# A change to a kernel

A Trainium2 kernel in Tile for eight cores. Each change is traced through the code before it is run; then its result is given, and at the end why.

## The inputs

From the reference program:

~~~python
D_MODEL = 1024
BATCH = 1
SEQ = 512
DEPTH = 1
GLA_HEADS = 4
GLA_DK = D_MODEL // 8
GLA_DV = D_MODEL // 4
GLA_GATE_RANK = 16
GLA_TAU = 16.0
GLA_CHUNK = 64
GLA_K_WIDTH = GLA_HEADS * GLA_DK
GLA_V_WIDTH = GLA_HEADS * GLA_DV
ATT_GROUPS = ((128, 1), (512, 4), (2048, 16))
ATT_HEADS_PER_GROUP = 8
ATT_HEAD_DIM = 64
ATT_BLOCK = 128
ROT_DIM = ATT_HEAD_DIM // 4
ROPE_THETA = 500000.0
ATT_QKV_WIDTH = len(ATT_GROUPS) * ATT_HEADS_PER_GROUP * ATT_HEAD_DIM
ATT_OUT_WIDTH = ATT_HEADS_PER_GROUP * ATT_HEAD_DIM
IN_SPLIT_SIZES = (GLA_K_WIDTH, GLA_K_WIDTH, GLA_V_WIDTH, GLA_V_WIDTH, GLA_GATE_RANK,
                  ATT_QKV_WIDTH, ATT_QKV_WIDTH, ATT_QKV_WIDTH, D_MODEL, D_MODEL)
IN_WIDTH = sum(IN_SPLIT_SIZES)
N_EXPERTS = 32
TOP_K = 4
EXPERT_FF = D_MODEL
SWIGLU_LIMIT = 7.0
SWIGLU_ALPHA = 1.702
MOE_BLOCK = 128
EPS = 1e-5
kernel_name = 'hybrid_gla_dilated_attn_moe'
_drawn_inputs = setup_float32
def setup_float32(seed: int = 0) -> dict:
    key = jax.random.key(0)
    ks = jax.random.split(key, 17)
    def nrm(k, shape, scale):
        return jax.random.normal(k, shape, jnp.float32) * scale
    return {
        'x': nrm(ks[0], (BATCH, SEQ, D_MODEL), 1.0),
        'norm_mix_g': 1.0 + nrm(ks[1], (DEPTH, D_MODEL), 0.02),
        'w_in': nrm(ks[2], (DEPTH, D_MODEL, IN_WIDTH), D_MODEL ** -0.5),
        'gla_gate_up': nrm(ks[3], (DEPTH, GLA_GATE_RANK, GLA_K_WIDTH), GLA_GATE_RANK ** -0.5),
        'gla_gate_bias': nrm(ks[4], (DEPTH, GLA_K_WIDTH), 0.1),
        'gla_norm_g': 1.0 + nrm(ks[5], (DEPTH, GLA_DV), 0.02),
        'w_branch_gla': nrm(ks[6], (DEPTH, GLA_V_WIDTH, D_MODEL), GLA_V_WIDTH ** -0.5),
        'w_branch_att': nrm(ks[7], (DEPTH, ATT_OUT_WIDTH, D_MODEL), ATT_OUT_WIDTH ** -0.5),
        'w_mix_out': nrm(ks[8], (DEPTH, D_MODEL, D_MODEL), D_MODEL ** -0.5),
        'norm_ffn_g': 1.0 + nrm(ks[9], (DEPTH, D_MODEL), 0.02),
        'router_w': nrm(ks[10], (DEPTH, D_MODEL, N_EXPERTS), D_MODEL ** -0.5),
        'router_b': nrm(ks[11], (DEPTH, N_EXPERTS), 0.01),
        'expert_w_gate_up': nrm(ks[12], (DEPTH, N_EXPERTS, D_MODEL, 2 * EXPERT_FF), D_MODEL ** -0.5),
        'expert_b_gate_up': nrm(ks[13], (DEPTH, N_EXPERTS, 2 * EXPERT_FF), 0.01),
        'expert_w_down': nrm(ks[14], (DEPTH, N_EXPERTS, EXPERT_FF, D_MODEL), EXPERT_FF ** -0.5),
        'expert_b_down': nrm(ks[15], (DEPTH, N_EXPERTS, D_MODEL), 0.01),
        'norm_final_g': 1.0 + nrm(ks[16], (D_MODEL,), 0.02),
    }
def setup_float32(seed=0):
    import zlib
    import numpy as np
    out = dict(_drawn_inputs(seed))
    spreads = {}
    factors = {'expert_b_gate_up': 8.0, 'expert_b_down': 8.0, 'norm_final_g': 2.859}
    for name, (base, spread) in spreads.items():
        noise = np.random.default_rng([zlib.crc32(name.encode()), seed]).standard_normal(out[name].shape)
        drawn = base * np.exp(spread * noise) if base else spread * noise
        out[name] = jnp.asarray(drawn.astype(out[name].dtype))
    for name, factor in factors.items():
        out[name] = (out[name] * factor).astype(out[name].dtype)
    return out
def setup_inputs():
    return {k: jnp.asarray(v).astype(jnp.bfloat16) for k, v in setup_float32(0).items()}
~~~

## The kernel

This version passes the check below.

~~~python
import numpy as np
import ml_dtypes
from concourse import mybir
import concourse.bass as bass
BF = mybir.dt.bfloat16
F32 = mybir.dt.float32
FH = mybir.dt.float16
A = mybir.AluOpType
AF = mybir.ActivationFunctionType
RG = [list(range(8))]
EPS = 1e-5
CAP = 96
ALLC = ("core_a", "core_b", "hbm")
def input_shard_spec():
    return {
        "gla_gate_up": (None, None, ("core_a", "core_b")),
        "gla_gate_bias": (None, ("core_a", "core_b")),
        "gla_norm_g": (None, "hbm"),
        "w_branch_gla": (None, None, ALLC),
        "w_branch_att": (None, None, ALLC),
        "w_mix_out": (None, ALLC, None),
        "expert_w_gate_up": (None, ALLC, None, None),
        "expert_b_gate_up": (None, ALLC, None),
        "expert_w_down": (None, ALLC, None, None),
    }
def _tables():
    bf = ml_dtypes.bfloat16
    ident = np.eye(128, dtype=np.float32)
    ii = np.arange(128)
    NEG = -1e30
    q, k = ii[:, None], ii[None, :]
    g0 = np.concatenate([np.where(k >= q, 0.0, NEG), np.where(k <= q, 0.0, NEG)], 1)
    def dil(d):
        off = np.where((q - k) % d == 0, 0.0, NEG)
        dg = np.where(((q - k) % d == 0) & (k <= q), 0.0, NEG)
        return np.concatenate([off, off, off, dg], 1)
    masks = np.concatenate([g0, dil(4), dil(16)], 1)
    j, i = ii[:, None], ii[None, :]
    glam = ((j // 64 == i // 64) & (j <= i)).astype(np.float32)
    ustrict = (j < i).astype(np.float32)
    rot = np.zeros((128, 128), np.float32)
    for h in range(2):
        for m in range(8):
            rot[h * 64 + m + 8, h * 64 + m] = 1
            rot[h * 64 + m, h * 64 + m + 8] = 1
    cb = np.concatenate([rot, glam, ustrict, masks], 1).astype(bf)
    ident = ident.astype(bf)
    inv = 500000.0 ** (-np.arange(8, dtype=np.float32) * (2.0 / 16))
    ang = (np.arange(512, dtype=np.float32)[:, None] * inv[None, :]).astype(np.float32)
    c, s = np.cos(ang).T, np.sin(ang).T
    C = np.ones((64, 512), np.float32)
    S = np.zeros((64, 512), np.float32)
    C[0:8] = c
    C[8:16] = c
    S[0:8] = -s
    S[8:16] = s
    ct = np.tile(C, (2, 1)).astype(np.float16)
    st = np.tile(S, (2, 1)).astype(np.float32)
    return ident, cb, ct, st
def kernel(tc, ins, outs):
    nc = tc.nc
    out = outs[0]
    id_np, cb_np, ct_np, st_np = _tables()
    id_d = nc.inline_tensor(id_np, name="id_tab")
    cb_d = nc.inline_tensor(cb_np, name="cb_tab")
    ct_d = nc.inline_tensor(ct_np, name="ct_tab")
    st_d = nc.inline_tensor(st_np, name="st_tab")
    pid = nc.sync.partition_id()
    hid = pid // 2
    oth = nc.s_assert_within(pid + 1 - 2 * (pid - 2 * hid), 0, 7)
    w_in = ins["w_in"]
    def dma(o, i):
        return nc.sync.dma_start(out=o, in_=i)
    def tt(o, a, b, op, eng=None):
        return (eng or nc.vector).tensor_tensor(out=o, in0=a, in1=b, op=op)
    def ts(o, i, s1, op0, s2=None, op1=None, eng=None):
        kw = {} if op1 is None else dict(op1=op1)
        return (eng or nc.vector).tensor_scalar(out=o, in0=i, scalar1=s1, scalar2=s2, op0=op0, **kw)
    def stt(o, a, s, b, op0, op1, **kw):
        return nc.vector.scalar_tensor_tensor(out=o, in0=a, scalar=s, in1=b, op0=op0, op1=op1, **kw)
    def act(o, i, f, **kw):
        return nc.scalar.activation(out=o, in_=i, func=f, **kw)
    def mm(o, l, r, st, sp, **kw):
        return nc.tensor.matmul(o, lhsT=l, rhs=r, start=st, stop=sp, **kw)
    def exch(out_, in_, **kw):
        with tc.collective(replica_groups=RG, shared_outs=[out_], sems=1) as cc:
            (s,) = cc.sems
            inc = cc.remote_dma_broadcast_einops(out_, in_, remote_sem=s, **kw)
            cc.wait_inc(s, inc, acquire=[out_])
    import contextlib
    es = contextlib.ExitStack()
    with es:
        cst = es.enter_context(tc.sbuf_pool(name="cst", bufs=1))
        wp = es.enter_context(tc.sbuf_pool(name="wp", bufs=3))
        pe_cm = tc.sbuf_pool(name="pe", bufs=1)
        pe = pe_cm.__enter__()
        psa = es.enter_context(tc.psum_pool(name="psa", bufs=4))
        pool = [psa]
        def ps(shape=(128, 512), dt=F32):
            return pool[0].tile(list(shape), dt, tag="ps", name="ps")
        def bank(tag, bufs, esz):
            n = 2048 if tag == "t2" else {"b8": 8192, "b4": 4096, "t1": 1024}[tag]
            def f(shape, dt, name):
                return cst.tile(shape, dt, tag=tag, bufs=bufs, name=name)
            return f
        b8 = bank("b8", 2, 0)
        b4 = bank("b4", 4, 0)
        t2 = bank("t2", 5, 0)
        t1 = bank("t1", 3, 0)
        ones = cst.tile([128, 128], BF, name="ones")
        nc.vector.memset(ones[:], 1.0)
        xT = pe.tile([128, 8, 512], FH, name="xT")
        rmask = pe.tile([128, 512], BF, name="rmask")
        nc.vector.memset(rmask[:], 1.0)
        nc.vector.memset(rmask[:].rearrange("p (c i) -> p c i", i=64)[:, :, 0:1], 0.0)
        def warm(rhs, n):
            p = ps()
            for i in range(n):
                mm(p[:, 0:rhs.shape[-1]], ones[:], rhs, True, True)
        ident = cst.tile([128, 128], BF, name="ident")
        dma(ident[:], id_d[:])
        x_sb = pe.tile([128, 4, 1024], BF, name="x_sb", offset=0)
        for b in range(4):
            dma(x_sb[:, b, :], ins["x"][0, b * 128:(b + 1) * 128, :])
        vr = pe.tile([26, 128], BF, name="vr")
        dma(vr[0:8, :], ins["norm_mix_g"][0].rearrange("(k p) -> k p", p=128))
        dma(vr[8:16, :], ins["norm_ffn_g"][0].rearrange("(k p) -> k p", p=128))
        dma(vr[16:24, :], ins["norm_final_g"].rearrange("(k p) -> k p", p=128))
        dma(vr[24:25, :], ins["gla_gate_bias"][0:1, :])
        dma(vr[25:26, :], ins["gla_norm_g"][0:1, :])
        c128 = pid * 128
        c64 = pid * 64
        def wload(dst, off, n):
            dma(dst, w_in[0, :, bass.ds(off, n)].rearrange("(k p) n -> p k n", p=128))
        R1 = 16384
        wV = pe.tile([128, 8, 464], BF, name="wV", offset=R1)
        wA = [pe.tile([128, 8, 128], BF, name="wA%d" % i, offset=R1 + 7424 + 2048 * i) for i in range(8)]
        R2 = R1 + 7424 + 16384
        wload(wA[0][:, :, 0:64], c64 + 3088, 64)
        wload(wA[0][:, :, 64:128], c64 + 3600, 64)
        wload(wV[:, :, 448:464], 3072, 16)
        wload(wV[:, :, 192:320], c128 + 1024, 128)
        wload(wV[:, :, 320:448], oth * 128 + 1024, 128)
        for g in range(3):
            wload(wV[:, :, g * 64:(g + 1) * 64], c64 + (6160 + g * 512), 64)
        wload(wA[1][:, :, 0:64], c64 + 4624, 64)
        wload(wA[1][:, :, 64:128], c64 + 5136, 64)
        cb = cst.tile([128, 128], BF, name="ustr")
        rg = pe.tile([128, 256], BF, name="rg")
        dma(rg[:], cb_d[:, 0:256])
        rot, glam = rg[:, 0:128], rg[:, 128:256]
        ct = pe.tile([128, 512], FH, name="ct")
        dma(ct[:], ct_d[:])
        st = pe.tile([128, 512], F32, name="st")
        dma(st[:], st_d[:])
        wload(wA[2][:, :, 0:64], c64 + 4112, 64)
        wload(wA[2][:, :, 64:128], c64 + 5648, 64)
        gup = pe.tile([16, 128], BF, name="gup")
        dma(gup[:], ins["gla_gate_up"][0])
        wload(wA[3][:], hid * 128, 128)
        wload(wA[4][:], hid * 128 + 512, 128)
        masks = pe.tile([128, 1280], BF, name="masks")
        dma(masks[:], cb_d[:, 384:384 + 1280])
        mslice = lambda g, n: masks[:, {0: 256, 1: 768, 2: 1280}[g] - n:{0: 256, 1: 768, 2: 1280}[g]]
        wload(wA[5][:], c128 + 2048, 128)
        wload(wA[6][:], c128 + 7696, 128)
        wload(wA[7][:], c128 + 8720, 128)
        xo = pe.tile([64, 1024], BF, name="xo")
        dma(xo[:], ins["x"][0, bass.ds(c64, 64), :])
        wbg = t2([128, 8, 128], BF, "wbg")
        dma(wbg[:], ins["w_branch_gla"][0].rearrange("(s p) n -> p s n", p=128))
        wba = t2([64, 8, 128], BF, "wba")
        dma(wba[:], ins["w_branch_att"][0].rearrange("(s p) n -> p s n", p=64))
        wmix = t2([128, 1024], BF, "wmix")
        dma(wmix[:], ins["w_mix_out"][0])
        ustr = cb
        dma(ustr[:], cb_d[:, 256:384])
        rw_b = cst.tile([128, 8, 32], BF, name="rw_b")
        dma(rw_b[:], ins["router_w"][0].rearrange("(k p) n -> p k n", p=128))
        rb_b = cst.tile([64, 32], BF, name="rb_b")
        dma(rb_b[:], ins["router_b"][0:1, :].broadcast_to([64, 32]))
        bdn = cst.tile([32, 1024], BF, name="bdn")
        dma(bdn[:], ins["expert_b_down"][0])
        br = pe.tile([32, 256], BF, name="br")
        dma(br[:], ins["expert_b_gate_up"][0].rearrange("e (t n) -> (e t) n", n=256))
        def wsrc(e, i):
            return ins["expert_w_gate_up"][0, e, :, i * 1024:(i + 1) * 1024] if i < 2 else ins["expert_w_down"][0, e]
        def wtile(pool_, e, i, gate=None):
            t = pool_.tile([128, 8, 1024], BF, tag="w", name="w")
            src = wsrc(e, i)
            for q in range(4):
                if gate is not None:
                    nc.gpsimd.tensor_copy(t[0:1, 2 * q, 0:1], gate)
                dma(t[:, 2 * q:2 * q + 2], src[q * 256:(q + 1) * 256].rearrange("(k p) n -> p k n", p=128))
            return t
        wt = {}
        order = [(e, i) for e in range(4) for i in range(3)]
        for e, i in order[:3]:
            wt[e, i] = wtile(wp, e, i)
        identh = cst.tile([128, 128], FH, name="identh")
        mh1 = cst.tile([128, 1], F32, name="mh1")
        nc.vector.memset(mh1[:], -0.5)
        epst = cst.tile([128, 1], F32, name="epst")
        nc.vector.memset(epst[:], EPS)
        nc.scalar.preload_act_table_set("natural_log_exp_and_others")
        ssq = cst.tile([128, 4], F32, name="ssq")
        rss, xss, pts = [], [None] * 4, [None] * 4
        def x_sq(b):
            junk = pe.tile([128, 1024], BF, name="junk%d" % b, offset=12288 + 2048 * (b % 2))
            if b == 0:
                stt(junk[:], x_sb[:, b, :], 1.0, x_sb[:, b, :], A.mult, A.mult, accum_out=ssq[:, b:b + 1])
            else:
                act(junk[:], x_sb[:, b, :], AF.Square, accum_out=ssq[:, b:b + 1])
        def x_ts(b):
            rs = cst.tile([128, 1], F32, name="rs", bufs=4)
            ts(rs[:], ssq[:, b:b + 1], 1.0 / 1024, A.mult, EPS, A.add)
            nc.gpsimd.tensor_tensor(out=rs[:], in0=rs[:], in1=mh1[:], op=A.pow)
            rss.append(rs)
        def x_xs(b):
            xs = pe.tile([128, 1024], FH, name="xs%d" % b, offset=8192 + 2048 * (b % 2))
            ts(xs[:], x_sb[:, b, :], rss[b][:, 0:1], A.mult)
            p = ps(shape=(128, 1024), dt=FH)
            for k in range(8):
                nc.tensor.transpose(p[:, k * 128:(k + 1) * 128], xs[:, k * 128:(k + 1) * 128], identh[:])
            pts[b] = p
        def x_ev(b):
            pv = pts[b][:].rearrange("p (k j) -> p k j", k=8)
            tt(xT[:, 0:5, b * 128:(b + 1) * 128], pv[:, 0:5, :], gmix[:, 0:5].unsqueeze(2).broadcast_to([128, 5, 128]), A.mult)
            for k in range(5, 8):
                act(xT[:, k, b * 128:(b + 1) * 128], pv[:, k, :], AF.Copy, scale=gmix[:, k:k + 1])
        ET = mybir.EngineType
        with tc.manual_schedule(engines={ET.PE, ET.DVE, ET.Activation}):
            warm(rmask[:], 14)
            nc.vector.tensor_copy(identh[:], ident[:])
            for b in range(4):
                x_sq(b)
            p = ps(dt=BF)
            nc.tensor.transpose(p[:, 0:26], vr[:], ident[0:26, 0:26])
            vec = cst.tile([128, 26], F32, name="vec")
            gmix, gffn, gfin, gbias, gng = vec[:, 0:8], vec[:, 8:16], vec[:, 16:24], vec[:, 24:25], vec[:, 25:26]
            x_ts(0)
            x_ts(1)
            x_xs(0)
            nc.vector.tensor_copy(vec[:], p[:, 0:26])
            warm(rmask[:], 2)
            x_xs(1)
            x_ts(2)
            x_ev(0)
            warm(rmask[:], 2)
            x_xs(2)
            x_ts(3)
            x_ev(1)
            warm(rmask[:], 3)
            x_xs(3)
            x_ev(2)
            warm(rmask[:], 4)
            x_ev(3)
        def proj(t):
            p = ps()
            for k in range(8):
                mm(p[:], wA[t][:, k, :], xT[:, k, :], k == 0, k == 7)
            return p
        roped = [None] * 3
        lows = [None] * 3
        def rope_tile(t):
            p = proj(t)
            raw = pe.tile([128, 512], FH, name="raw", bufs=2)
            nc.scalar.copy(raw[:], p[:])
            p2 = ps()
            mm(p2[:], rot, raw[:], True, True)
            o = pe.tile([128, 512], FH, name="ro%d" % t)
            ta = pe.tile([128, 512], FH, name="ta")
            tt(o[:], raw[:], ct[:], A.mult, eng=nc.gpsimd)
            tt(ta[:], p2[:], st[:], A.mult)
            tt(o[:], o[:], ta[:], A.add)
            lo = pe.tile([64, 512], FH, name="lo%d" % t)
            nc.scalar.copy(lo[:], o[64:128, :])
            roped[t], lows[t] = o, lo
        rope_tile(0)
        avt = pe.tile([128, 4, 192], FH, name="avt")
        gvt = pe.tile([128, 4, 256], FH, name="gvt")
        glt = pe.tile([128, 4, 16], FH, name="glt")
        for b in range(4):
            p = ps()
            for k in range(8):
                mm(p[:, 0:464], xT[:, k, b * 128:(b + 1) * 128], wV[:, k, :], k == 0, k == 7)
            nc.vector.tensor_copy(glt[:, b, :], p[:, 448:464])
            nc.scalar.copy(avt[:, b, :], p[:, 0:192])
            nc.scalar.copy(gvt[:, b, :], p[:, 192:448])
        p = ps(dt=FH)
        for b in range(4):
            nc.tensor.transpose(p[0:16, b * 128:(b + 1) * 128], glt[:, b, :], identh[:])
        glrT = pe.tile([16, 512], FH, name="glrT", offset=12288)
        nc.vector.tensor_copy(glrT[:], p[0:16, :])
        zp = ps()
        mm(zp[:], gup[:], glrT[:], True, True)
        s32 = lambda name, i: pe.tile([128, 512], F32, name=name, offset=2048 * i)
        za, zm, bcs, e1, e2 = s32("za", 0), s32("zm", 1), s32("bcs", 2), s32("e1", 3), s32("e2", 4)
        act(za[:], zp[:], AF.Abs, bias=gbias)
        act(za[:], za[:], AF.Exp, scale=-1.0)
        act(za[:], za[:], AF.Ln, bias=1.0)
        ts(zm[:], zp[:], gbias, A.add, 0.0, A.min)
        tt(zm[:], zm[:], za[:], A.subtract)
        nc.vector.tensor_tensor_scan(out=bcs[:], data0=rmask[:], data1=zm[:], initial=0.0, op0=A.mult, op1=A.add)
        lnb = cst.tile([128, 1], F32, name="lnb")
        nc.vector.memset(lnb[:], float(np.log(128.0 ** -0.5)))
        dec = pe.tile([128, 8], F32, name="dec")
        act(e2[:], bcs[:], AF.Exp, scale=-1.0 / 16)
        act(dec[:], bcs[:].rearrange("p (c i) -> p c i", i=64)[:, :, 63], AF.Exp, scale=1.0 / 16)
        act(e1[:], bcs[:], AF.Exp, scale=1.0 / 16, bias=lnb[:, 0:1])
        rope_tile(1)
        rope_tile(2)
        qT = [roped[0][0:64, :], lows[0][:], roped[2][0:64, :]]
        kT = [roped[1][0:64, :], lows[1][:], lows[2][:]]
        qe = pe.tile([128, 512], BF, name="qe")
        ke = pe.tile([128, 512], BF, name="ke")
        kd = pe.tile([128, 512], BF, name="kd")
        ysa = pe.tile([64, 512], FH, name="ysa")
        oh = []
        def gla_k():
            p = proj(4)
            tt(ke[:], p[:], e2[:], A.mult)
            tt(kd[:].rearrange("p (c i) -> p c i", i=64), ke[:].rearrange("p (c i) -> p c i", i=64),
               dec[:].unsqueeze(2).broadcast_to([128, 8, 64]), A.mult)
            p = proj(3)
            tt(qe[:], p[:], e1[:], A.mult)
        def gla_state():
            p = ps(dt=BF)
            for b in range(4):
                nc.tensor.transpose(p[:, b * 128:(b + 1) * 128], kd[:, b * 128:(b + 1) * 128], ident[:])
            kdt = pe.tile([128, 4, 128], BF, name="kdt")
            nc.scalar.copy(kdt[:].rearrange("p b n -> p (b n)"), p[:])
            atp = ps()
            for b in range(4):
                s = slice(b * 128, (b + 1) * 128)
                mm(atp[:, s], ke[:, s], qe[:, s], True, True)
            at = pe.tile([128, 512], BF, name="at")
            tt(at[:].rearrange("p (b i) -> p b i", b=4), atp[:].rearrange("p (b i) -> p b i", b=4),
               glam.unsqueeze(1).broadcast_to([128, 4, 128]), A.mult)
            sprev = None
            up = [None, None]
            stb = pe.tile([128, 7, 256], BF, name="stb", offset=12288)
            for n in range(7):
                h0 = (n % 2) * 64
                if n % 4 < 2:
                    up[n % 2] = ps()
                pn = up[n % 2][:, (n % 4) // 2 * 256:(n % 4) // 2 * 256 + 256]
                mm(pn, kdt[h0:h0 + 64, n // 2, :], gvt[h0:h0 + 64, n // 2, :], True, True)
                stf = pe.tile([128, 256], F32, name="stf", bufs=2)
                if n == 0:
                    nc.vector.tensor_copy(stf[:], pn)
                else:
                    stt(stf[:], sprev[:], dec[:, n:n + 1], pn, A.mult, A.add)
                sprev = stf
                nc.gpsimd.tensor_copy(stb[:, n, :], stf[:])
            for half in range(2):
                p = ps()
                vs = slice(half * 128, half * 128 + 128)
                for b in range(4):
                    mm(p[:, b * 128:(b + 1) * 128], gvt[:, b, vs], at[:, b * 128:(b + 1) * 128], True, False, skip_group_check=True)
                    for n in (2 * b, 2 * b + 1):
                        if n > 0:
                            mm(p[:, n * 64:(n + 1) * 64], stb[:, n - 1, vs], qe[:, n * 64:(n + 1) * 64], False, n == 2 * b + 1, skip_group_check=True)
                oh.append(p)
        def sigm(o, z, tmp):
            ts(tmp, z, -80.0, A.max)
            act(tmp, tmp, AF.Exp, scale=-1.0)
            act(tmp, tmp, AF.Ln, bias=1.0)
            act(o, tmp, AF.Exp, scale=-1.0)
        s32b = lambda name: pe.tile([128, 512], F32, name=name, offset={"gz": 0, "gs": 2048, "rsd": 4096, "gt": 10240}[name])
        gs, gz = s32b("gs"), s32b("gz")
        def gla_gr():
            p = proj(5)
            ts(gz[:], p[:], gng, A.mult)
            sigm(gs[:], p[:], gs[:])
            tt(gz[:], gz[:], gs[:], A.mult)
        def gla_out():
            ssp = ps()
            for half in (1, 0):
                sq = pe.tile([128, 512], BF, name="sq%d" % half, offset=R1 + 5120 + 1024 * half)
                act(sq[:], oh[half][:], AF.Square)
                mm(ssp[:], ones[:], sq[:], half == 1, half == 0)
            rsd = s32b("rsd")
            act(rsd[:], ssp[:], AF.Ln, scale=1.0 / 256, bias=epst[:, 0:1])
            act(rsd[:], rsd[:], AF.Exp, scale=-0.5)
            tt(gz[:], gz[:], oh[0][:], A.mult)
            ysg = pe.tile([128, 512], FH, name="ysg")
            tt(ysg[:], gz[:], rsd[:], A.mult)
            yg_all = b8([128, 8, 512], FH, "yg_all")
            exch(yg_all[:], ysg[:], repeat="R p f -> S p R f")
            return yg_all
        def att(qb):
            nks = [min(qb + 1, 2), qb + 1, qb + 1]
            nblk = sum(nks)
            tot = nblk * 128
            parts = [[0, 1], [2]] if nblk > 8 else [[0, 1, 2]]
            mx = pe.tile([128, 8], F32, name="mx", bufs=2)
            pr = pe.tile([128, 1280], FH, name="pr%d" % qb, offset=R1 + 2560 * (qb % 2))
            done = []
            base = 0
            for pi, gs_ in enumerate(parts):
                sc = pool[0].tile([128, 1024], F32, tag="sc", bufs=2, name="sc")
                segs = []
                off = 0
                for g in gs_:
                    n = nks[g] * 128
                    a = off
                    while a < off + n:
                        e_ = min((a // 512 + 1) * 512, off + n)
                        segs.append((g, a, e_, a - off, n))
                        a = e_
                    off += n
                for g, a, e_, o, n in segs:
                    mm(sc[:, a:e_], ident[:], mslice(g, n)[:, o:o + e_ - a], a % 512 == 0, False, skip_group_check=True)
                for g, a, e_, o, n in segs:
                    k0 = (qb + 1) * 128 - n + o
                    mm(sc[:, a:e_], qT[g][:, qb * 128:(qb + 1) * 128], kT[g][:, k0:k0 + e_ - a], False, True, skip_group_check=True)
                nc.vector.tensor_reduce(out=mx[:, 4 * pi:4 * pi + 1], in_=sc[:, 0:off], axis=mybir.AxisListType.X, op=A.max)
                done.append((sc, off, base))
                base += off
            if len(parts) > 1:
                tt(mx[:, 0:1], mx[:, 0:1], mx[:, 4:5], A.max)
            ts(mx[:, 1:2], mx[:, 0:1], -0.125, A.mult)
            for pi, (sc, n, o) in enumerate(done):
                act(pr[:, o:o + n], sc[:, 0:n], AF.Exp, scale=0.125, bias=mx[:, 1:2], accum_out=mx[:, 2 + 3 * pi:3 + 3 * pi])
            if len(parts) > 1:
                tt(mx[:, 2:3], mx[:, 2:3], mx[:, 5:6], A.add)
            nc.vector.reciprocal(mx[:, 3:4], mx[:, 2:3])
            ts(pr[:, 0:tot], pr[:, 0:tot], mx[:, 3:4], A.mult)
            prT = pe.tile([128, 10, 128], FH, name="prT%d" % qb, offset=R1 + 7424 + 2560 * (qb % 2))
            for s0 in range(0, nblk, 5):
                m = min(5, nblk - s0)
                p = ps(shape=(128, 1024), dt=FH)
                for i in range(m):
                    nc.tensor.transpose(p[:, i * 128:(i + 1) * 128], pr[:, (s0 + i) * 128:(s0 + i + 1) * 128], identh[:])
                cp = nc.vector.tensor_copy if s0 else nc.scalar.copy
                cp(prT[:, s0:s0 + m, :].rearrange("p a b -> p (a b)"), p[:, 0:m * 128])
            blk = 0
            otp = ps()
            for g in range(3):
                for kb in range(qb + 1 - nks[g], qb + 1):
                    mm(otp[0:64, 0:128], avt[:, kb, g * 64:(g + 1) * 64], prT[:, blk, :], blk == 0, blk == nblk - 1)
                    blk += 1
            nc.scalar.copy(ysa[:, qb * 128:(qb + 1) * 128], otp[0:64, 0:128])
        sgs = []
        def gates():
            for t in (6, 7):
                p = proj(t)
                z = cst.tile([128, 512], FH, name="sg%d" % t)
                zt = s32b("gt")
                sigm(z[:], p[:], zt[:])
                sgs.append(z)
        gla_k()
        gla_gr()
        gla_state()
        att(3)
        att(2)
        yg_all = gla_out()
        gates()
        att(1)
        att(0)
        ya_all = b8([64, 8, 512], FH, "ya_all")
        exch(ya_all[:], ysa[:], repeat="R p f -> S p R f")
        p = ps(dt=BF)
        for k in range(8):
            nc.tensor.transpose(p[:, k * 64:(k + 1) * 64], xo[:, k * 128:(k + 1) * 128], ident[0:64, 0:64])
        xoT = t1([128, 512], BF, "xoT")
        nc.scalar.copy(xoT[:], p[:])
        p = ps(dt=BF)
        for two in range(2):
            nc.tensor.transpose(p[:, two * 32:two * 32 + 32], br[:, bass.ds(two, 128, step=2)], ident[0:32, 0:32])
        bgu = cst.tile([128, 2, 4, 8], F32, name="bgu")
        nc.vector.tensor_copy(bgu[:].rearrange("p a b c -> p (a b c)"), p[:, 0:64])
        rw = cst.tile([128, 8, 32], F32, name="rw")
        tt(rw[:], rw_b[:], gffn.unsqueeze(2).broadcast_to([128, 8, 32]), A.mult, eng=nc.gpsimd)
        rbf = cst.tile([64, 32], F32, name="rbf")
        nc.gpsimd.tensor_copy(rbf[:], rb_b[:])
        pe_cm.__exit__(None, None, None)
        wp2 = es.enter_context(tc.sbuf_pool(name="wp2", bufs=5, reuse_waits="tile"))
        pg = ps()
        for s in range(8):
            mm(pg[:], wbg[:, s, :], yg_all[:, s, :], s == 0, s == 7)
        mg = t2([128, 512], F32, "mg")
        tt(mg[:], pg[:], sgs[0][:], A.mult)
        pat = ps()
        for s in range(8):
            mm(pat[:], wba[:, s, :], ya_all[:, s, :], s == 0, s == 7)
        mgb = t1([128, 512], BF, "mgb")
        mga = cst.tile([128, 512], F32, name="mga")
        tt(mga[:], pat[:], sgs[1][:], A.mult)
        tt(mgb[:], mg[:], mga[:], A.add)
        rcv2 = []
        for hf in range(2):
            snd2 = b4([128, 8, 4, 64], BF, "snd2")
            for d in range(4):
                dt = hf * 4 + d
                p = ps()
                mm(p[:], wmix[:, dt * 128:(dt + 1) * 128], mgb[:], True, True)
                src = p[:].rearrange("p (r j) -> p r j", r=8)
                if dt % 2:
                    nc.vector.tensor_copy(snd2[:, :, d, :], src)
                else:
                    nc.scalar.copy(snd2[:, :, d, :], src)
            r_ = b4([128, 8, 256], BF, "rcv2")
            exch(r_[:], snd2[:].rearrange("p r d j -> p r (d j)"), rearrange="R p S f -> S p R f")
            rcv2.append(r_)
        warm(snd2[:].rearrange("p r d j -> p (r d j)")[:, 0:512], 4)
        wt[order[3]] = wtile(wp2, *order[3], gate=rcv2[1][0:1, 0, 0:1])
        hT = cst.tile([128, 512], F32, name="hT")
        hnTb = t1([128, 512], FH, "hnTb")
        sp_ = ps()
        lp = ps()
        for hf in range(2):
            s_ = slice(hf * 256, hf * 256 + 256)
            hp = ps()
            mm(hp[:, 0:256], ident[:], xoT[:, s_], True, False)
            for s in range(8):
                mm(hp[:, 0:256], ident[:], rcv2[hf][:, s, :], False, s == 7)
            nc.vector.tensor_copy(hT[:, s_], hp[:, 0:256])
            sq2 = cst.tile([128, 256], BF, name="sq2", bufs=2)
            act(sq2[:], hT[:, s_], AF.Square)
            nc.vector.tensor_copy(hnTb[:, s_], hT[:, s_])
            for k in range(4):
                mm(sp_[0:64, 0:1], sq2[:, k * 64:(k + 1) * 64], ones[:, 0:1], hf == 0 and k == 0, hf == 1 and k == 3)
            for k in range(4):
                kk = hf * 4 + k
                mm(lp[0:64, 0:32], hT[:, kk * 64:(kk + 1) * 64], rw[:, kk, :], kk == 0, kk == 7)
        def rstd_of(sp, nm_):
            r = cst.tile([64, 1], F32, name=nm_)
            ts(r[:], sp[0:64, 0:1], 1.0 / 1024, A.mult, EPS, A.add)
            nc.gpsimd.tensor_tensor(out=r[:], in0=r[:], in1=mh1[0:64, :], op=A.pow)
            return r
        r2 = rstd_of(sp_, "r2")
        p = ps(shape=(128, 1024), dt=FH)
        for k in range(8):
            nc.tensor.transpose(p[0:64, k * 128:(k + 1) * 128], hnTb[:, k * 64:(k + 1) * 64], identh[:])
        hnk = t2([64, 1024], FH, "hnk")
        act(hnk[:], p[0:64, :], AF.Copy, scale=r2[:, 0:1])
        lg = cst.tile([64, 32], F32, name="lg")
        stt(lg[:], lp[0:64, 0:32], r2[:, 0:1], rbf[:], A.mult, A.add)
        mx8 = cst.tile([64, 8], F32, name="mx8")
        nc.vector.max(out=mx8[:], in_=lg[:])
        nm = cst.tile([64, 1], F32, name="nm")
        ts(nm[:], mx8[:, 0:1], -1.0, A.mult)
        gex = cst.tile([64, 32], F32, name="gex")
        act(gex[:], lg[:], AF.Exp, bias=nm[:, 0:1])
        gsum = cst.tile([64, 2], F32, name="gsum")
        nc.vector.memset(mx8[:, 4:8], 3.0e38)
        lg2 = cst.tile([64, 32], F32, name="lg2")
        nc.vector.match_replace(out=lg2[:], in_to_replace=mx8[:], in_values=lg[:], imm_value=-3.0e38)
        msk = cst.tile([64, 32], F32, name="msk")
        tt(msk[:], lg2[:], lg[:], A.not_equal)
        stt(gex[:], gex[:], 1.0, msk[:], A.mult, A.mult, accum_out=gsum[:, 0:1])
        nc.vector.reciprocal(gsum[:, 1:2], gsum[:, 0:1])
        gd = cst.tile([64, 32], F32, name="gd")
        ts(gd[:], gex[:], gsum[:, 1:2], A.mult)
        ga = cst.tile([128, 4, 4], F32, name="ga")
        exch(ga[:], gd[:], rearrange="R (j p) (S e) -> S (R p) j e", sizes=dict(j=4, p=16))
        warm(hnTb[:], 16)
        hn_all = cst.tile([128, 4, 1024], FH, name="hn_all")
        exch(hn_all[:], hnk[:], repeat="R (j p) f -> S (R p) j f", sizes=dict(j=4, p=16))
        for n_ in range(4, 8):
            wt[order[n_]] = wtile(wp2, *order[n_], gate=hn_all[0:1, 0, 0:1])
        gdb = cst.tile([64, 32], BF, name="gdb")
        nc.vector.tensor_copy(gdb[:], gd[:])
        p = ps(dt=BF)
        nc.tensor.transpose(p[0:32, 0:64], gdb[:], ident[0:64, 0:64])
        gdT = cst.tile([32, 64], BF, name="gdT")
        nc.vector.tensor_copy(gdT[:], p[0:32, 0:64])
        pqs = [pool[0].tile([128, 1024], F32, tag="sc", bufs=2, name="pq%d" % i) for i in range(2)]
        for t_ in pqs:
            nc.vector.memset(t_[:], 0.0)
        for n_ in range(8, 12):
            wt[order[n_]] = wtile(wp if n_ < 11 else wp2, *order[n_])
        mk = cst.tile([128, 16], BF, name="mk")
        gav = ga[:].rearrange("p j e -> p (j e)")
        ts(mk[:], gav, 0.0, A.is_gt)
        pp = ps()
        mm(pp[:, 0:16], ustr[:], mk[:], True, False, skip_group_check=True)
        for sh in (1, 2, 3):
            mm(pp[:, 4 * sh:16], ones[:], mk[:, 0:16 - 4 * sh], False, False, skip_group_check=True)
        pos = cst.tile([128, 16], F32, name="pos")
        ts(pos[:], mk[:], -10000.0, A.mult, 10000.0, A.add)
        tt(pos[:], pos[:], pp[:, 0:16], A.add)
        for j in range(4):
            mm(pp[:, 16:20], ones[:], mk[:, 4 * j:4 * j + 4], False, j == 3, skip_group_check=True)
        cnt = cst.tile([1, 4], mybir.dt.int32, name="cnt")
        ts(cnt[:], pp[0:1, 16:20], 1.0, A.max, float(CAP), A.min)
        iot = cst.tile([128, CAP], FH, name="iot")
        nc.gpsimd.iota(iot[:], pattern=[[1, CAP]], base=0, channel_multiplier=0, allow_small_or_imprecise_dtypes=True)
        P = cst.tile([128, 4, 4, CAP], FH, name="P")
        for e in range(4):
            for j in range(4):
                ts(P[:, j, e, :], iot[:], pos[:, j * 4 + e:j * 4 + e + 1], A.is_equal)
        xg = b8([128, 8, 4, CAP], BF, "xg")
        for eh in range(2):
            for k in range(8):
                p = ps()
                for j in range(4):
                    mm(p[:, 0:2 * CAP], hn_all[:, j, k * 128:(k + 1) * 128], P[:, j, 2 * eh:2 * eh + 2, :].rearrange("p e s -> p (e s)"), j == 0, j == 3)
                o = xg[:, k, 2 * eh:2 * eh + 2, :].rearrange("p e s -> p (e s)")
                if k % 2:
                    ts(o, p[:, 0:2 * CAP], gffn[:, k:k + 1], A.mult)
                else:
                    act(o, p[:, 0:2 * CAP], AF.Copy, scale=gffn[:, k:k + 1])
        srs = [nc.tensor.shape_register(e) for e in range(4)]
        regs = [nc.tensor.value_load(cnt[0:1, e:e + 1], min_val=1, max_val=CAP) for e in range(4)]
        nc.tensor.move_shape(srs, [((1, regs[e]), (1, 1), (1, 1), (1, 1)) for e in range(4)])
        PT = [t2([CAP, 2, 512], FH, "PT") for _ in range(2)]
        ysb = b8([CAP, 4, 1024], BF, "ysb")
        def pgt(e):
            pgm = cst.tile([128, 4, CAP], FH, name="pgm", bufs=2)
            for j in range(4):
                c = j * 4 + e
                ts(pgm[:, j, :], iot[:], pos[:, c:c + 1], A.is_equal, gav[:, c:c + 1], A.mult)
            p = ps(dt=FH)
            for j in range(4):
                nc.tensor.transpose(p[0:CAP, j * 128:(j + 1) * 128], pgm[:, j, :], identh[:])
            nc.scalar.copy(PT[e // 2][:, e % 2, :], p[0:CAP, :])
        def gate_up(e):
            aT = []
            for q in range(2):
                pq = pqs[q]
                for two in (0, 1):
                    for f in range(4):
                        ft = q * 4 + f
                        for k in range(8):
                            mm(pq[:, two * 512 + f * CAP:two * 512 + (f + 1) * CAP].shape_from_register(srs[e]), wt[e, q][:, k, bass.ds(f * 256 + two, 128, step=2)], xg[:, k, e, :].shape_from_register(srs[e]), k == 0, k == 7)
                pgu = [pq[:, 0:512], pq[:, 512:1024]]
                m_ = lambda name, bufs: cst.tile([128, 4, CAP], FH if name != "ub" else BF, name=name, tag=name, bufs=bufs)
                pv = lambda p: p[:, 0:4 * CAP].rearrange("p (f s) -> p f s", f=4)
                bb = lambda two: bgu[:, two, e, q * 4:q * 4 + 4].unsqueeze(2).broadcast_to([128, 4, CAP])
                gb = cst.tile([128, 4, CAP], F32, name="gb", bufs=1)
                tt(gb[:], pv(pgu[0]), bb(0), A.add)
                ts(gb[:], gb[:], 7.0, A.min)
                gl = m_("gl", 2)
                act(gl[:], gb[:], AF.Sigmoid, scale=1.702)
                ub = cst.tile([128, 4, CAP], F32, name="ub", bufs=1)
                tt(ub[:], pv(pgu[1]), bb(1), A.add)
                ts(ub[:], ub[:], 7.0, A.min, -7.0, A.max)
                a_ = m_("aT", 4)
                tt(gb[:], gb[:], gl[:], A.mult)
                stt(a_[:], ub[:], 1.0, gb[:], A.add, A.mult)
                aT.append(a_)
            return aT
        def down(e, aT):
            for hh in range(2):
                p = ps()
                for f in range(8):
                    mm(p[0:CAP, :], aT[f // 4][:, f % 4, :], wt[e, 2][:, f, hh * 512:(hh + 1) * 512], f == 0, f == 7)
                cp = nc.scalar.copy if hh else nc.vector.tensor_copy
                cp(ysb[:, e, hh * 512:(hh + 1) * 512], p[0:CAP, :])
        prev = None
        for e in range(4):
            cur = gate_up(e)
            pgt(e)
            if prev is not None:
                down(e - 1, prev)
            prev = cur
        down(3, prev)
        rcv4 = []
        for hf in range(2):
            snd4 = b4([128, 8, 4, 64], BF, "snd4")
            for d in range(4):
                k = hf * 4 + d
                p = ps()
                for e in range(4):
                    mm(p[:], ysb[:, e, k * 128:(k + 1) * 128], PT[e // 2][:, e % 2, :], e == 0, e == 3)
                src = p[:].rearrange("p (j r q) -> p j r q", j=4, r=8)
                dst = snd4[:, :, d, :].rearrange("p r (j q) -> p j r q", j=4)
                if k % 2:
                    nc.vector.tensor_copy(dst, src)
                else:
                    nc.scalar.copy(dst, src)
            r_ = b4([128, 8, 256], BF, "rcv4")
            exch(r_[:], snd4[:].rearrange("p r d j -> p r (d j)"), rearrange="R p S f -> S p R f")
            rcv4.append(r_)
        h2b = t1([128, 512], BF, "h2b")
        sp4 = ps()
        for hf in range(2):
            s_ = slice(hf * 256, hf * 256 + 256)
            fp = ps()
            for k in range(4):
                kk = hf * 4 + k
                mm(fp[:, k * 64:(k + 1) * 64], bdn[:, kk * 128:(kk + 1) * 128], gdT[:], k == 0, False, skip_group_check=True)
            for s in range(8):
                mm(fp[:, 0:256], ident[:], rcv4[hf][:, s, :], False, s == 7, skip_group_check=True)
            h2 = cst.tile([128, 256], F32, name="h2", bufs=1)
            tt(h2[:], fp[:, 0:256], hT[:, s_], A.add)
            sq4 = cst.tile([128, 256], BF, name="sq2", bufs=2)
            act(sq4[:], h2[:], AF.Square)
            v3 = lambda ap: ap.rearrange("p (k j) -> p k j", k=4)
            tt(v3(h2b[:, s_]), v3(h2[:]), gfin[:, hf * 4:hf * 4 + 4].unsqueeze(2).broadcast_to([128, 4, 64]), A.mult)
            for k in range(4):
                mm(sp4[0:64, 0:1], sq4[:, k * 64:(k + 1) * 64], ones[:, 0:1], hf == 0 and k == 0, hf == 1 and k == 3)
        r4 = rstd_of(sp4, "r4")
        p = ps(shape=(128, 1024), dt=BF)
        for k in range(8):
            nc.tensor.transpose(p[0:64, k * 128:(k + 1) * 128], h2b[:, k * 64:(k + 1) * 64], ident[:])
        ob = t2([64, 1024], BF, "ob")
        for hf in range(2):
            s_ = slice(hf * 512, hf * 512 + 512)
            if hf:
                ts(ob[:, s_], p[0:64, s_], r4[:, 0:1], A.mult)
            else:
                act(ob[:, s_], p[0:64, s_], AF.Copy, scale=r4[:, 0:1])
            oall = b4([128, 4, 512], BF, "oall")
            exch(oall[:], ob[:, s_], repeat="R (j p) f -> S (R p) j f", sizes=dict(j=4, p=16))
            for j in range(4):
                eng = nc.sync if j % 2 else nc.scalar
                eng.dma_start(out=out[0].rearrange("(r j p) f -> j r p f", r=8, j=4)[j, :, :, s_], in_=oall[:, j, :])
~~~

## The check

Each version is built for the chip and then run in the instruction-level simulator with its race detector on. The run must end, and the outputs must be finite and agree with the reference within bounds. A version can fail by a data race, a semaphore race, a deadlock, NaN or inf, wrong values, a read of memory that it has not written, or a refusal by the build. The simulator fills memory that was never written with NaN and refuses most reads of bytes that still belong to an earlier tile. Tile gives a tile its slot at its first write; tiles of one tag take their slots in the order in which the code first writes them, while other ready work may be reordered; a deadlock over slots is found when the kernel is built. The race detector takes semaphore waits and drains, with what follows from them, as order. Queue order serves between TensorE's matmuls and transposes, except in the row-tile case below; on another engine it does not order a compute instruction's write after an earlier compute instruction's read, whatever the distance. It also counts as data races, when nothing orders them, two engines on one PSUM bank and 32-partition quadrant, reads included; two matmuls from different row tiles of one tiling mode into one bank and quadrant; and two Pool instructions in which different Q7 cores both read or both write the same 16 partitions, the cores being counted from each operand's start partition. A wait on an engine's compute instruction covers its earlier compute instructions. Most reads of SBUF or PSUM bytes last written under another tensor's name are refused, padding included.

## Change 1, to the kernel above

~~~diff
--- before.py
+++ after.py
@@ -149,9 +149,9 @@
         rg = pe.tile([128, 256], BF, name="rg")
         dma(rg[:], cb_d[:, 0:256])
         rot, glam = rg[:, 0:128], rg[:, 128:256]
-        ct = pe.tile([128, 512], FH, name="ct")
+        ct = pe.tile([128, 512], FH, name="ct", offset=R2 + 2048)
         dma(ct[:], ct_d[:])
-        st = pe.tile([128, 512], F32, name="st")
+        st = pe.tile([128, 512], F32, name="st", offset=R2)
         dma(st[:], st_d[:])
         wload(wA[2][:, :, 0:64], c64 + 4112, 64)
         wload(wA[2][:, :, 64:128], c64 + 5648, 64)
@@ -264,7 +264,7 @@
         lows = [None] * 3
         def rope_tile(t):
             p = proj(t)
-            raw = pe.tile([128, 512], FH, name="raw", bufs=2)
+            raw = pe.tile([128, 512], FH, name="raw%d" % t, offset=R2 + 3072 + 1024 * (t % 2))
             nc.scalar.copy(raw[:], p[:])
             p2 = ps()
             mm(p2[:], rot, raw[:], True, True)
@@ -367,7 +367,7 @@
             act(tmp, tmp, AF.Exp, scale=-1.0)
             act(tmp, tmp, AF.Ln, bias=1.0)
             act(o, tmp, AF.Exp, scale=-1.0)
-        s32b = lambda name: pe.tile([128, 512], F32, name=name, offset={"gz": 0, "gs": 2048, "rsd": 4096, "gt": 10240}[name])
+        s32b = lambda name: pe.tile([128, 512], F32, name=name, offset={"gz": R1 + 7424 + 6144, "gs": R1 + 7424 + 8192, "rsd": R2, "gt": R2 + 3072}[name])
         gs, gz = s32b("gs"), s32b("gz")
         def gla_gr():
             p = proj(5)
@@ -477,6 +477,8 @@
         nc.gpsimd.tensor_copy(rbf[:], rb_b[:])
         pe_cm.__exit__(None, None, None)
         wp2 = es.enter_context(tc.sbuf_pool(name="wp2", bufs=5, reuse_waits="tile"))
+        wt[order[3]] = wtile(wp2, *order[3])
+        wt[order[4]] = wtile(wp2, *order[4], gate=ysa[0:1, 0:1])
         pg = ps()
         for s in range(8):
             mm(pg[:], wbg[:, s, :], yg_all[:, s, :], s == 0, s == 7)
@@ -505,7 +507,7 @@
             exch(r_[:], snd2[:].rearrange("p r d j -> p r (d j)"), rearrange="R p S f -> S p R f")
             rcv2.append(r_)
         warm(snd2[:].rearrange("p r d j -> p (r d j)")[:, 0:512], 4)
-        wt[order[3]] = wtile(wp2, *order[3], gate=rcv2[1][0:1, 0, 0:1])
+        wt[order[5]] = wtile(wp2, *order[5], gate=snd2[0:1, 0, 0, 0:1])
         hT = cst.tile([128, 512], F32, name="hT")
         hnTb = t1([128, 512], FH, "hnTb")
         sp_ = ps()
@@ -559,8 +561,8 @@
         warm(hnTb[:], 16)
         hn_all = cst.tile([128, 4, 1024], FH, name="hn_all")
         exch(hn_all[:], hnk[:], repeat="R (j p) f -> S (R p) j f", sizes=dict(j=4, p=16))
-        for n_ in range(4, 8):
-            wt[order[n_]] = wtile(wp2, *order[n_], gate=hn_all[0:1, 0, 0:1])
+        for n_ in range(6, 8):
+            wt[order[n_]] = wtile(wp2, *order[n_], gate=hnk[0:1, 0:1])
         gdb = cst.tile([64, 32], BF, name="gdb")
         nc.vector.tensor_copy(gdb[:], gd[:])
         p = ps(dt=BF)
~~~

### Trace

1. Hunks in order.
 - `ct` and `st` move from automatic placement in `pe` to R2+2048 (1024 B) and R2 (2048 B).
 - `raw`, formerly one tag with two buffers, becomes `raw0`, `raw1`, `raw2` at R2+3072+1024*(t%2).
 - `gz`, `gs`, `rsd`, `gt` (2048 B each) move from 0, 2048, 4096, 10240 to R1+13568, R1+15616, R2, R2+3072.
 - After `pe` is closed, `wt[order[3]]` is loaded without a gate and `wt[order[4]]` is gated on `ysa[0:1, 0:1]`.
 - `order[5]` replaces `order[3]` after the second exchange pair and is gated on `snd2`.
 - The later loop covers 6 and 7, gated on `hnk`. Tag `w` of `wp2` keeps five slots.

2. Layout. R1 = 16384. `wV` is 8*464*2 = 7424 B, so `wA[0]` starts at 23808, `wA[i]` at 23808+2048*i, and R2 = 40192 is the end of `wA[7]`. The new block is `st` 40192..42240, `ct` 42240..43264, `raw0`/`raw2` 43264..44288 and `raw1` 44288..45312. No other explicit offset but those of `rsd` and `gt` reaches past R2, and these two stay inside the block. The block is 5120 B. The automatic tiles removed are 1024 + 2048 + 2*1024 = 5120 B. The sum is neutral, so space is not the issue.

3. Can a rope tile read table bytes that were overwritten? `rsd` covers `st` at 40192..42240. The last read of `st` is `tt(ta[:], p2[:], st[:], A.mult)` in `rope_tile(2)`, and `rsd` is first written in `gla_out`, later in the code. `ct` has no later owner. `raw2` replaces `raw0`, whose readers are the `rot` matmul and the Pool multiply of trip 0. Both come before `nc.scalar.copy(raw[:], p[:])` of trip 2, so Tile's slot wait falls on finished accessors, with the same spacing as two buffers gave. Trip 1 uses its own 1024 B. Each read sees bytes written under its own name.

4. `gt` covers 43264..45312, which is exactly all three raws. Its first write is `ts(tmp, z, -80.0, A.max)` in `gates()`, after `rope_tile(2)`. The second trip of `gates()` (t = 7) reuses the same place, and its write follows the four uses of trip 6. No earlier tile is needed again, so no slot cycle forms here.

5. `gz` is at 16384+7424+6144 = 29952, the bytes of `wA[3]`; `gs` at 32000, those of `wA[4]`. `gs, gz = s32b("gs"), s32b("gz")` runs before `gla_k()` reads `wA[4]` and `wA[3]`. Does the early call take those weights away? The slot is given at the first write: `ts(gz[:], p[:], gng, A.mult)` in `gla_gr`, after `gla_k` has issued `proj(4)` and `proj(3)`. That closes it. The wait of `gz` is on `proj(3)`, whose PSUM tile is earlier in tag `ps` than that of `proj(5)`, so no cycle appears.

6. Does an attention tile overlap the moved pair? `prT` is at 23808+2560*(qb%2), ending at 28928 and so below 29952. `pr` ends at 16384+5120 = 21504. `sq0` and `sq1` lie at 21504..23552. `wA[5]` begins at 34048, where `gs` ends. `gz` and `gs` stay intact until `gla_out` consumes `gz`.

7. Order 3, ungated. Its DMAs write 16384 B of `wp2`. If that pool starts where `pe` started, slot 0 covers `pe` bytes 0..16384. The owners there are `x_sb`, `xs`, `junk`, `za`..`e2`, `glrT` and `stb`. All their accesses precede the exit in the code; the last are `e1` in `gla_k` and `stb` in the output matmuls of `gla_state`. Formerly the `rcv2` gate implied that all were done. Now only the releases that `reuse_waits="tile"` asks for do it, and Tile makes a release depend on all accessors. Moving `gz`, `gs`, `rsd` and `gt` out merely makes these releases earlier. The three later DMAs of the tile sit behind the same wait on the sync sequencer, which the Trainium skill's DMA page says is where DMA waits happen. Under those releases the overwrite is ordered.

8. Order 4's gate: `nc.gpsimd.tensor_copy(t[0:1, 2 * q, 0:1], gate)` with `gate=ysa[0:1, 0:1]`. `ysa` belongs to `pe`, which has already exited. Who wrote the bytes? Column 0 is written by `nc.scalar.copy(ysa[:, qb * 128:(qb + 1) * 128], otp[0:64, 0:128])` at qb = 0, the last attention block, under the name `ysa`. Has a new tile taken them first? Explicit offsets fill 0..45312, so an automatic `ysa` should lie beyond 45312. Order 4 takes slot 1, 16384..32768. Order 3 took 0..16384. Neither covers `ysa`, so the gate does not wait on its own source. Whether the builder objects to an access traced after the pool's exit is not in the printed lines; release generation by all accessors speaks for tracking it.

9. Could a later slot overwrite `ysa` during that read? Orders 5 to 7 own 32768..81920. Their Pool gate copies write one element at the start of each quarter, and their DMAs wait on those copies. A wait on a Pool compute instruction covers its earlier compute instructions, so the DMA writes come after the gates' `ysa` reads. The gate elements of orders 5 to 7 lie at 4096-byte steps; only one falling on the first two bytes of `ysa` would need the release wait itself. The remote DMA that reads `ysa` in `exch(ya_all[:], ysa[:], ...)` is an accessor traced before the exit, so the release covers it.

10. Operands of the other gates. `snd2[0:1, 0, 0, 0:1]` is [1, 1] bf16, from the hf = 1 tile written by ScalarE at dt = 4. `hnk[0:1, 0:1]` is [1, 1] fp16 in SBUF. The Pool copy converts, and the DMA overwrites the element afterwards. No operand is in PSUM, which Pool cannot reach by the Trainium skill's PSUM page. All start at partition 0, so core 0 does each one.

11. Lifetimes of those gates. In `t2` the tiles are wbg, wba, wmix, mg, hnk, PT, PT, ob. With five slots `hnk` holds the fifth, while the last three reuse slots of tiles whose last reads come before those of `hnk`, so it is never overwritten. In `b4` the first tile after `rcv2` that can reuse the slot of `snd2` (hf = 1) is `snd4` of hf = 0, long after the gate.

12. Slot order in `wp2`: 3, 4, 5, 6, 7, then `order[11]` reuses that of order 3, which `gate_up(1)` has read. This is the same sequence as before. For hangs: order 4 waits on attention only; order 5 on `snd2`, which needs `yg_all` and `ya_all`, exchanged earlier in the code; 6 and 7 on `hnk`. None waits on weights loaded behind it.

13. Weighing. Values are unchanged: the same weights reach the same `wt` entries, and every moved tile is written before it is read. The riskiest access is the Pool read of `ysa` after `pe` closes. It is covered by `ysa`'s own column-0 write and by slots 0 and 1 lying below it. Next is the ungated order 3, covered by the per-tile waits. If something fails, a builder refusal of the late read or an untracked reuse race is the likeliest. The forecast is a pass.

Verdict before the run: it passes the check (chance of passing: 66 in 100).

### Result

The version deadlocked.

~~~text
concourse.bass_interp.DeadlockException: Deadlock detected!
Core 0, ins I-821, BassTilePoolBoundary (release boundary of pool pe) from kernel.py::478 deadlocked waiting for instruction I-831, InstTensorCopy from kernel.py::193 to complete in instruction I-821
Core 0, ins I-821, BassTilePoolBoundary (release boundary of pool pe) from kernel.py::478 deadlocked waiting for instruction I-833, InstTensorCopy from kernel.py::193 to complete in instruction I-821
Core 0, ins I-821, BassTilePoolBoundary (release boundary of pool pe) from kernel.py::478 deadlocked waiting for instruction I-2206, BassTileRelease from test.py::544 to start in instruction I-821
Core 0, ins I-822, BassTilePoolBoundary (alloc boundary of pool wp2) from kernel.py::479 deadlocked waiting for instruction I-821, BassTilePoolBoundary (release boundary of pool pe) from kernel.py::478 to start in instruction I-822
Core 0, ins I-826, InstDMACopy from kernel.py::73 deadlocked waiting for instruction I-822, BassTilePoolBoundary (alloc boundary of pool wp2) from kernel.py::479 to complete in instruction I-826
Core 0, ins I-827, InstDMACopy from kernel.py::73 deadlocked waiting for instruction I-822, BassTilePoolBoundary (alloc boundary of pool wp2) from kernel.py::479 to complete in instruction I-827
Core 0, ins I-828, InstDMACopy from kernels/til
~~~

## Trying a fix

The release boundary of pool `pe`, I-821, waits for the `InstTensorCopy` instructions I-831 and I-833 of line 193, the gate copies in `wtile`, and for I-2206, a tile release that is likely the one of `ysa`. The allocation boundary of `wp2`, I-822, waits for I-821. The gate copies write a tile of `wp2`, so they need I-822 first, and they read `ysa`, a tile of `pe` traced after `pe_cm.__exit__`. That closes the cycle. The line at fault is the one with `gate=ysa[0:1, 0:1]`. The message is cut after the DMAs, which only wait behind I-822. The repair needs a gate outside `pe` that still follows attention. `ya_all` is in `cst` and is filled from `ysa`, without extra space. The gates on `snd2` and `hnk` already read `cst`.

~~~diff
--- before.py
+++ after.py
@@ -479,5 +479,5 @@
         wp2 = es.enter_context(tc.sbuf_pool(name="wp2", bufs=5, reuse_waits="tile"))
         wt[order[3]] = wtile(wp2, *order[3])
-        wt[order[4]] = wtile(wp2, *order[4], gate=ysa[0:1, 0:1])
+        wt[order[4]] = wtile(wp2, *order[4], gate=ya_all[0:1, 0, 0:1])
         pg = ps()
         for s in range(8):
~~~

No access to a `pe` tile is left after its exit, so I-821 no longer needs an instruction behind I-822. The read of `ya_all` waits for its announced count, as the former gate on `rcv2` did, and `ysb` takes that slot much later. No tile is added. The remaining risk is a race or wait cycle that the deadlock hid, in the ungated order 3 or the moved `pe` tiles; the trace supports both, so a pass is likelier. Chance of passing: 82 in 100.

The patched version passed the check.

The pass confirms that reading `ysa` after the exit closed the cycle. No printed line shows I-831 or I-833 waiting for I-822; that link is inferred from their destination in `wp2` and from the DMAs I-826 and I-827, which do wait for it. The message prints I-2206 but not the tile it releases, so `ysa` stays a guess there. The patch cures the fault. It gives up a gate on this core's attention alone: order 4 now waits for `ya_all` from all cores. A `cst` copy of one `ysa` element made before the exit would keep that, unproven. The moved tiles and other gates passed only together, and not on a chip.

## Why change 1 failed

The rule comes from the message, together with Tile's release that depends on all accessors: a pool's release boundary waits for every reader of its tiles, those traced after the exit included, and a pool opened behind that boundary on the released pool's bytes holds every write into its tiles. Before the change, the gated `wp2` loads read `rcv2` and `hn_all`, both `cst` tiles, so the release of `pe` waited for nothing behind the opening of `wp2`.

On a chip. The build stops while the instructions are being ordered, so no program exists and nothing reaches a chip.

The trace in hindsight. Step 8 stood on the faulty line and turned away. It noted that `ysa` "belongs to `pe`, which has already exited", and took the release by all accessors as a sign that the late read was tracked and safe. The same rule makes that read something the pool's release must await. Its conclusion that "the gate does not wait on its own source" looked at who wrote the bytes and whether slots overlapped them, not at what the destination `t` waits for.

Step 7 assumed that `reuse_waits="tile"` left only per-tile waits; the message shows `wp2` DMAs held by a pool-wide alloc boundary. Step 9 ordered later DMAs after the `ysa` reads without asking whether those reads could start. Step 12 saw no hang because "order 4 waits on attention only", which omits the wait on `pe`. Step 13 ranked a builder refusal or an untracked reuse race as likeliest, so the hang was missed.

The printed order showed it: exit of `pe`, opening of `wp2`, then a copy from `ysa` into `wp2`. The patched version keeps that order and takes the gate from `ya_all` in `cst`.

To carry over. When an instruction added after a pool's exit reads a tile of that pool, check where it writes: if the destination belongs to a pool whose opening waits for that exit, the release and the instruction wait on each other. Gate such a load on a tile from a pool that stays open.
